# A change to a kernel

A Trainium2 kernel in Tile. Each change is traced through the code before it is run; then its result is given, and at the end why.

## The inputs

From the reference program:

~~~python
D_MODEL = 1024
BATCH = 1
SEQ = 512
DEPTH = 2
N_MIXERS = 2
D_FF = 2816
CONV_WIDTH = 3
MLSTM_HEADS = 4
MLSTM_QK_DIM = D_MODEL // 2 // MLSTM_HEADS
MLSTM_V_DIM = D_MODEL // MLSTM_HEADS
MLSTM_CHUNK = 64
MLSTM_IN_DIM = 2 * MLSTM_HEADS * MLSTM_QK_DIM + 2 * MLSTM_HEADS * MLSTM_V_DIM + 2 * MLSTM_HEADS
NORM_EPS = 1e-6
kernel_name = "hybrid_shortconv_mlstm_macaron"
_drawn_inputs = setup_inputs
def setup_inputs(seed: int = 0) -> dict:
    key = jax.random.key(seed)
    ks = jax.random.split(key, 20)
    D, F = D_MODEL, D_FF
    n_conv = (DEPTH + 1) // 2
    n_ml = DEPTH // 2
    nrm = lambda k, shape, scale: jax.random.normal(k, shape, jnp.float32) * scale
    forget_bias = jnp.linspace(3.0, 6.0, MLSTM_HEADS, dtype=jnp.float32)
    b_gates = jnp.concatenate([
        nrm(ks[10], (n_ml, MLSTM_HEADS), 0.1),
        forget_bias[None, :] + nrm(ks[11], (n_ml, MLSTM_HEADS), 0.1)], axis=-1)
    return {
        "x": nrm(ks[0], (BATCH, SEQ, D), 1.0),
        "norm_g": 1.0 + nrm(ks[1], (DEPTH, 3, D), 0.02),
        "ffn_w_gate": nrm(ks[2], (DEPTH, 2, D, F), D ** -0.5),
        "ffn_w_up": nrm(ks[3], (DEPTH, 2, D, F), D ** -0.5),
        "ffn_w_down": nrm(ks[4], (DEPTH, 2, F, D), F ** -0.5),
        "conv_w_in": nrm(ks[5], (n_conv, D, 3 * D), D ** -0.5),
        "conv_w": nrm(ks[6], (n_conv, CONV_WIDTH, D), CONV_WIDTH ** -0.5),
        "conv_w_out": nrm(ks[7], (n_conv, D, D), D ** -0.5),
        "mlstm_w_in": nrm(ks[8], (n_ml, D, MLSTM_IN_DIM), D ** -0.5),
        "mlstm_b_gates": b_gates,
        "mlstm_head_norm": 1.0 + nrm(ks[12], (n_ml, MLSTM_HEADS, MLSTM_V_DIM), 0.02),
        "mlstm_w_out": nrm(ks[9], (n_ml, D, D), D ** -0.5),
        "final_norm_g": 1.0 + nrm(ks[13], (D,), 0.02),
    }
def setup_inputs(seed=0):
    import zlib
    import numpy as np
    out = dict(_drawn_inputs(seed))
    spreads = {}
    factors = {}
    for name, (base, spread) in spreads.items():
        noise = np.random.default_rng([zlib.crc32(name.encode()), seed]).standard_normal(out[name].shape)
        drawn = base * np.exp(spread * noise) if base else spread * noise
        out[name] = __import__('jax').numpy.asarray(drawn.astype(out[name].dtype))
    for name, factor in factors.items():
        out[name] = (out[name] * factor).astype(out[name].dtype)
    return out
~~~

## The kernel

This version passes the check below. Parts that the changes do not touch are left out, as marked.

~~~python
from contextlib import ExitStack
import concourse.bass as bass
import concourse.tile as tile
from concourse import mybir
from concourse._compat import with_exitstack
F32 = mybir.dt.float32
F32R = mybir.dt.float32r
I32 = mybir.dt.int32
AF = mybir.ActivationFunctionType
ALU = mybir.AluOpType
P = 128
S = 512
NT = S // P
D = 1024
KD = D // P
FF = 2816
NF = FF // P
NH = 4
DQK = 128
DV = 256
EPS = 1e-6
CB = 8
VW = DV + 2
VP = (NH * DV + 8) // 3
C_G = 0
C_CW = 48
C_HN = 72
C_BG = 80
C_END = 88
WARM = 18
START = [
# ... lines 32 to 34 left out
NU = NF // 2
GROUPS = ((0, 4), (4, 8), (8, NU))
NG = len(GROUPS) - 1
NLAST = 2 * (NU - GROUPS[NG][0])
HT = S // 2
KH = KD // 2
@with_exitstack
def trunk_kernel(ctx: ExitStack, tc: tile.TileContext, a: dict, out: bass.AP):
    nc = tc.nc
    PSUM = bass.MemoryType.PSUM
    const = ctx.enter_context(tc.tile_pool(name="const", bufs=1))
    resp = ctx.enter_context(tc.tile_pool(name="resp", bufs=1))
    xp = ctx.enter_context(tc.tile_pool(name="xp", bufs=1))
    blkp = ctx.enter_context(tc.tile_pool(name="blkp", bufs=31))
    rawp = ctx.enter_context(tc.tile_pool(name="rawp", bufs=1))
    wp = ctx.enter_context(tc.tile_pool(name="wp", bufs=4))
    tmp = ctx.enter_context(tc.tile_pool(name="tmp", bufs=2))
    sml = ctx.enter_context(tc.tile_pool(name="sml", bufs=2))
    mmp = ctx.enter_context(tc.tile_pool(name="mmp", bufs=6, space=PSUM))
    smp = ctx.enter_context(tc.tile_pool(name="smp", bufs=2, space=PSUM))
    prm = const.tile([P, C_END], F32, name="prm")
    ident = const.tile([P, P], F32, name="ident")
    tri = const.tile([P, P], F32, name="tri")
    ones = const.tile([P, P], F32, name="ones")
    avg = const.tile([P, 1], F32, name="avg")
    onesr = const.tile([P, P], F32R, name="onesr")
    def gcol(idx, d):
        return prm[:, C_G + idx * KD + d : C_G + idx * KD + d + 1]
    def f32(t):
        return t.bitcast(F32)
    stream = []
    def plain(ap):
        stream.append((None, [ap]))
    def steps(u0, u1):
        at = {"s3": 0, "11": 1, "s2": 5, "12": 6, "s5": 9, "22": 10, "s4": 11}
        first = {"11": 0, "s3": 1, "12": 2, "s2": 5, "s5": 7, "22": 9, "s4": 10}
        second = {"11": 3, "s3": 4, "12": 6, "s2": 8, "s5": 16, "22": 17, "s4": 18}
        start = (
            {"11": 0, "s3": 1, "12": 3, "s2": 5, "s5": 7, "22": 9, "s4": 10},
            {"11": 2, "s3": 4, "12": 6, "s2": 8, "s5": 11, "22": 12, "s4": 13},
        )
        before = {"s5": 2, "22": 3, "s4": 5}
        last = {"s3": 0, "11": 1, "s2": 4, "12": 6, "s5": 7, "22": 8, "s4": 9}
        order = []
        for u in range(u0, u1):
            p = dict(at)
            if u0 == 2:
                p = dict(start[u - 2])
                order += [(v, u, k) for k, v in p.items()]
                continue
            if u == u0:
                p = dict(first)
            elif u == u0 + 1:
                p = {k: v - 7 for k, v in second.items()}
            if u == u1 - 1:
                p = dict(last)
            if u == u1 - 2:
                p.update({k: v + 7 for k, v in before.items()})
            order += [(7 * (u - u0) + v, u, k) for k, v in p.items()]
        return [(u, k) for _, u, k in sorted(order)]
    DOWN = [(u, k) for k in ("11", "s3", "12", "s2", "s5", "s4", "22") for u in range(2)]
    def fast_units(w, key, order):
        for u, k in order:
            b11, b12, b21, b22 = (w[u, n] for n in range(4))
            x, y = ("x", *key, u), ("y", *key, u)
            stream.append({
                "s3": (x, [b22, b12]), "s2": (x, [b11]), "22": (x, [b21]),
                "11": (y, [b11]), "s5": (y, [b12]), "12": ("one", [b21]), "s4": ("one", [b22]),
            }[k])
    for l in range(2):
        for j in range(2):
            for g, (u0, u1) in enumerate(GROUPS):
                if (l, j, g) == (0, 0, 0):
                    for n in range(4):
                        plain(a["w_gu"][l, j, 0, n])
                    for n in (0, 2, 1, 3):
                        plain(a["w_gu"][l, j, 1, n])
                    u0 = 2
                fast_units(a["w_gu"][l, j], (l, j), steps(u0, u1))
                if g < NG:
                    fast_units(a["w_dn"][l, j, g], (l, j, g), DOWN)
                else:
                    for c in range(NLAST):
                        plain(a["w_last"][c] if (l, j) == (1, 1) else a["w_down"][l, j, c])
            if j == 0 and l == 0:
                fast_units(a["c_in"], ("conv",), steps(0, 6))
                for d in range(KD):
                    plain((a["c_out"][d]))
            if j == 0 and l == 1:
                O = lambda *ii: [a["m_o"][i] for i in ii]
                QK = lambda h: [a["m_qk"][h], a["m_qk"][4 + h]]
                V = lambda p: [a["m_v"][p, c] for c in range(4)]
                for ap in (
                    V(0) + O(0, 1) + QK(0) + QK(1) + QK(2) + V(1)
                    + O(2, 3) + V(2) + QK(3) + O(4, 5) + O(6, 7)
                ):
                    plain(ap)
                for d in range(KD):
                    plain(a["m_out"][d])
    loaded = []
    pos = {"chunk": -1, "left": 0, "plain": 0}
    LOOK = 3
    RAW = {"rx": 3, "ry": 2, "rz": 2}
    chains = {}
    def raw_tile(tag, n):
        return rawp.tile([P, CB * P], F32, tag=tag, bufs=RAW[tag], name=f"{tag}{n}")
    def fetch():
        n = len(loaded)
        key, aps = stream[n]
        w = aps[0].shape[-1]
        if key is None or key == "one":
            if key:
                tag = "rz"
            else:
                if n < 8:
                    tag = ("rx", "ry", "ry", "rz")[n - 4]
                else:
                    tag = ("rz", "rx", "rz", "rx", "rx")[pos["plain"] % 5]
                    pos["plain"] += 1
            raw = raw_tile(tag, n)[:, :w]
            nc.sync.dma_start(raw, aps[0])
        else:
            if key not in chains:
                chains[key] = raw_tile("r" + key[0], n)
                nc.sync.dma_start(chains[key], aps[0])
# ... lines 160 to 163 left out
        wh = wp.tile([P, CB * P], F32R, tag="wh", name=f"wh{n}")[:, :w]
        wl = wp.tile([P, CB * P], F32R, tag="wl", name=f"wl{n}")[:, :w]
        nc.scalar.copy(wh, raw)
        nc.vector.tensor_tensor(wl, raw, f32(wh), op=ALU.subtract)
        loaded.append((wh, wl))
    first = {}
    def fetch_half(n, hf):
        if hf == 0:
            first[n] = raw_tile(("rx", "rx", "rz", "rz")[n], n)
        hs = slice(hf * S, hf * S + S)
        first[n, hf] = first[n][:, hs]
        nc.sync.dma_start(first[n, hf], stream[n][1][0][:, hs])
    def next_chunk():
        pos["chunk"] += 1
        while len(loaded) < min(len(stream), pos["chunk"] + 1 + LOOK):
            fetch()
        return loaded[pos["chunk"]]
    def next_block():
        if pos["left"] == 0:
            pos["cur"] = next_chunk()
            pos["left"] = CB
        b = CB - pos["left"]
        pos["left"] -= 1
        wh, wl = pos["cur"]
        return wh[:, b * P : (b + 1) * P], wl[:, b * P : (b + 1) * P]
    def mm3(ps, lh, ll, rh, rl, first, last):
        nc.tensor.matmul(ps, lhsT=lh, rhs=rh, start=first, stop=False)
        nc.tensor.matmul(ps, lhsT=lh, rhs=rl, start=False, stop=False)
        nc.tensor.matmul(ps, lhsT=ll, rhs=rh, start=False, stop=last)
    def group(ps, hs, ls, n):
        for k in range(n):
            wh, wl = next_block()
            mm3(ps, wh, wl, hs[k], ls[k], k == 0, k == n - 1)
    def blk(name, p=P, n=S):
        return blkp.tile([P, 516], F32, tag="blk", name=name)[:p, :n]
    def split(src, name, n=S, p=P):
        h = blkp.tile([P, 516], F32R, tag="blk", name=f"{name}h")[:p, :n]
        l = blkp.tile([P, 516], F32R, tag="blk", name=f"{name}l")[:p, :n]
        nc.scalar.copy(h, src)
        nc.vector.tensor_tensor(l, src, f32(h), op=ALU.subtract)
        return h, l
    def rsqrt(y, t, xm, x, n=None):
        nc.vector.tensor_scalar(
            t.bitcast(I32), x.bitcast(I32), 1, None, op0=ALU.arith_shift_right
        )
        nc.vector.tensor_scalar(
            y.bitcast(I32), t.bitcast(I32), -1.0, float(0x5F3759DF), op0=ALU.mult, op1=ALU.add
        )
        nc.vector.tensor_scalar_mul(xm, x, -0.5)
        for _ in range(3):
            nc.vector.tensor_tensor(t, y, y, op=ALU.mult)
            nc.vector.tensor_tensor(t, t, xm, op=ALU.mult)
            nc.vector.scalar_tensor_tensor(y, t, 1.5, y, op0=ALU.add, op1=ALU.mult)
    def rsqrt_small(x, n, name):
        y, t, xm = (
            sml.tile([P, n], F32, tag=f"rs_{k}", name=f"{name}_{k}") for k in "ytm"
        )
        rsqrt(y, t, xm, x)
        return y
    class Norm:
        def __init__(self, idx):
            self.idx = idx
            self.xh, self.xl = [None] * KD, [None] * KD
            self.xg = [None] * KD
            self.ss = None
            self.sp = {}
        def operands(self):
            self.xhl = [xp.tile([P, KD, S], F32R, tag=f"x{x}", name=f"x{x}{self.idx}") for x in "hl"]
        def scaled(self, d):
            h = res[d]
            g = gcol(self.idx, d)
            if d == 0:
                self.operands()
            xh, xl = (x[:, d, :] for x in self.xhl)
            nc.scalar.activation(xh, h, AF.Copy, scale=g)
            nc.vector.scalar_tensor_tensor(
                xl, h, g, f32(xh), op0=ALU.mult, op1=ALU.subtract
            )
            self.xh[d], self.xl[d] = xh, xl
        def gained(self, d):
            self.xg[d] = blk(f"xg{self.idx}_{d}")
            nc.scalar.activation(
                self.xg[d], res[d], AF.Copy, scale=gcol(self.idx, d)
            )
        def kept(self, d, n=S):
            if d == 0:
                self.operands()
            xh, xl = (x[:, d, :n] for x in self.xhl)
            nc.scalar.copy(xh, self.xg[d][:, :n])
            nc.vector.tensor_tensor(xl, self.xg[d][:, :n], f32(xh), op=ALU.subtract)
            self.xh[d], self.xl[d] = xh, xl
        def pair(self, kb, which):
            if (kb, which) not in self.sp:
                self.sp[kb, which] = [
                    blkp.tile([P, 516], F32R, tag="blk", name=f"s{which}{x}{self.idx}_{kb}")[:, :S]
                    .rearrange("p (a t) -> p a t", a=2)
                    for x in "hl"
                ]
            return self.sp[kb, which]
        def between_tokens(self, kb):
            x = self.xg[kb]
            s = tmp.tile([P, S], F32, tag="sq", name=f"s3_{self.idx}_{kb}")[:, :HT]
            nc.vector.tensor_tensor(s, x[:, :HT], x[:, HT:], op=ALU.subtract)
            h, l = (t[:, kb, HT:] for t in self.xhl)
            nc.scalar.copy(h, s)
            nc.vector.tensor_tensor(l, s, f32(h), op=ALU.subtract)
        def between_features(self, kb):
            x, y = self.xg[kb], self.xg[kb + KH]
            s = tmp.tile([P, S], F32, tag="t1", name=f"s5_{self.idx}_{kb}")
            s = s.rearrange("p (a t) -> p a t", a=2)
            q = tmp.tile([P, S], F32, tag="t2", name=f"s4_{self.idx}_{kb}")[:, :HT]
            nc.vector.tensor_tensor(s[:, 0, :], y[:, HT:], x[:, HT:], op=ALU.subtract)
            nc.vector.scalar_tensor_tensor(
                s[:, 1, :], s[:, 0, :], -1.0, x[:, :HT], op0=ALU.mult, op1=ALU.subtract
            )
            nc.vector.scalar_tensor_tensor(
                q, s[:, 1, :], -1.0, y[:, :HT], op0=ALU.mult, op1=ALU.subtract
            )
            h, l = self.pair(kb, 0)
            nc.scalar.copy(h, s)
            nc.vector.tensor_tensor(l, s, f32(h), op=ALU.subtract)
            h, l = (t[:, kb % 2, :] for t in self.pair(kb // 2, 1))
            nc.scalar.copy(h, q)
            nc.vector.tensor_tensor(l, q, f32(h), op=ALU.subtract)
        def operand(self, name, kb):
            if name in ("11", "12", "22", "s3"):
                d = kb + (name[1] == "2") * KH
                ts = slice(HT, S) if name in ("22", "s3") else slice(0, HT)
                return [x[:, d, ts] for x in self.xhl]
            if name == "s4":
                return [t[:, kb % 2, :] for t in self.pair(kb // 2, 1)]
            return [t[:, int(name == "s2"), :] for t in self.pair(kb, 0)]
        def feed(self, d):
            self.scaled(d)
            self.square(d)
        def feed_fast(self, d):
            self.gained(d)
            if d < KH:
                self.kept(d, HT)
                self.between_tokens(d)
            else:
                self.kept(d)
                self.between_features(d - KH)
            self.square(d)
        def square(self, d):
            h = res[d]
            if d == 0:
                self.ss = sml.tile([P, S], F32, tag="ss", bufs=1, name=f"ss{self.idx}")
                nc.scalar.activation(self.ss, h, AF.Square)
            else:
                if self.idx == 0:
                    sq = blk(f"sq0_{d}")
                else:
                    sq = tmp.tile([P, S], F32, tag="sq", name=f"sq{self.idx}_{d}")
                nc.scalar.activation(sq, h, AF.Square)
                nc.vector.tensor_tensor(self.ss, self.ss, sq, op=ALU.add)
        def stats(self):
            n = self.idx
            ps = smp.tile([P, 512], F32, tag="sm", name=f"st{n}")
            for t in range(NT):
                nc.tensor.matmul(
                    ps[:, t : t + 1], lhsT=self.ss[:, t * P : (t + 1) * P], rhs=avg,
                    start=True, stop=True,
                )
            x, y, xm = (
                sml.tile([P, NT], F32, tag=f"st_{k}", bufs=1, name=f"st{k}{n}") for k in "xtm"
            )
            self.rcol = sml.tile([P, NT], F32, tag="rcol", bufs=1, name=f"rcol{n}")
            nc.vector.tensor_scalar_add(x, ps[:, :NT], EPS)
            rsqrt(self.rcol, y, xm, x)
            rh = sml.tile([P, NT], F32R, tag="st_h", bufs=1, name=f"sth{n}")
            nc.vector.tensor_copy(rh, self.rcol)
            nc.vector.tensor_tensor(xm, self.rcol, f32(rh), op=ALU.subtract)
            dh = tmp.tile([P, NT, P], F32R, tag="t1", name=f"dh{n}")
            dl = tmp.tile([P, NT, P], F32R, tag="t2", name=f"dl{n}")
            nc.vector.tensor_tensor(
                dh, ident[:, None, :].to_broadcast([P, NT, P]),
                f32(rh)[:, :, None].to_broadcast([P, NT, P]), op=ALU.mult,
            )
            for t in range(NT):
                nc.scalar.activation(dl[:, t, :], ident, AF.Copy, scale=xm[:, t : t + 1])
            pb = smp.tile([P, 512], F32, tag="sm", name=f"sb{n}")
            nc.tensor.matmul(pb, lhsT=onesr, rhs=dh.rearrange("p n c -> p (n c)"), start=True, stop=False)
            nc.tensor.matmul(pb, lhsT=onesr, rhs=dl.rearrange("p n c -> p (n c)"), start=False, stop=True)
            self.rb = sml.tile([P, S], F32, tag="rb", bufs=1, name=f"rb{n}")
            nc.scalar.copy(self.rb, pb)
    def psum(name):
        return mmp.tile([P, 512], F32, tag="mm", name=name)
    def fast_product(ps, src, name, first=False, last=False):
        wh, wl = next_chunk()
        for kb in range(KH):
            xh, xl = src.operand(name, kb)
            for f in range(2):
                o = ps[:, f * HT : (f + 1) * HT]
                c = slice((kb * 2 + f) * P, (kb * 2 + f + 1) * P)
                st = first and kb == 0 and f == 0
                en = last and kb == KH - 1
                nc.tensor.matmul(o, lhsT=wh[:, c], rhs=xh, start=st, stop=False, skip_group_check=True)
                nc.tensor.matmul(o, lhsT=wh[:, c], rhs=xl, start=False, stop=False, skip_group_check=True)
                nc.tensor.matmul(o, lhsT=wl[:, c], rhs=xh, start=False, stop=en, skip_group_check=True)
    def two(t):
        return t.rearrange("p (f t) -> p f t", f=2)
    def tok(pt, n):
        return pt[:, :, n * HT : (n + 1) * HT]
    def spread(r, n):
        return r[:, None, n * HT : (n + 1) * HT].to_broadcast([P, 2, HT])
    def quad(units, tag, u, k, src):
        s = units.setdefault(u, {"done": []})
        s["done"].append(k)
        def bank(x):
            s[x] = psum(f"{x}{tag}_{u}")
        def kept(x, ps, t):
            s[x] = tmp.tile([P, S], F32, tag=t, name=f"{x}{tag}_{u}")
            nc.scalar.copy(s[x], ps)
        if k == "s3":
            bank("B")
            fast_product(s["B"], src, k, first=True)
            kept("p7", s["B"], "sq")
        elif k == "11":
            bank("A")
            fast_product(s["A"], src, k, first=True)
            kept("s1", s["A"], "t1")
        elif k == "12":
            bank("C")
            fast_product(s["C"], src, k, first=True, last=True)
            nc.vector.tensor_tensor(s["s1"], s["C"], s["s1"], op=ALU.add)
        elif k == "s2":
            fast_product(s["A"], src, k)
            kept("u2", s["A"], "t2")
        elif k == "s5":
            fast_product(s["A"], src, k)
            nc.vector.scalar_tensor_tensor(
                s["p7"], s["A"], -1.0, s["p7"], op0=ALU.mult, op1=ALU.subtract
            )
        elif k == "22":
            fast_product(s["B"], src, k, last=True)
            nc.vector.tensor_tensor(s["u2"], s["B"], s["u2"], op=ALU.add)
        elif k == "s4":
            fast_product(s["A"], src, k, last=True)
        return s
    def ffn(tag, norm, nxt):
        ph, pl = [None] * NF, [None] * NF
        turned = [0]
        def rb(n):
            return spread(norm.rb, n)
        def gate(g, n):
            nc.vector.tensor_tensor(two(g), two(g), rb(n), op=ALU.mult)
            nc.scalar.activation(g, g, AF.Silu)
            nc.vector.scalar_tensor_tensor(
                two(g), two(g), 0.5, rb(n), op0=ALU.mult, op1=ALU.mult
            )
        units, pts = {}, {}
        def hidden(u):
            if u not in pts:
                pts[u] = sml.tile([P, 2, 516], F32, tag="pt", bufs=4, name=f"pt{tag}_{u}")[:, :, :S]
        class Down:
            def __init__(self, g):
                self.u0 = GROUPS[g][0]
                self.sp = {}
            def part(self, i, n, m):
                return tok(pts[self.u0 + 2 * n + i], m)
            def split(self, name, i, src):
                self.sp[name, i] = [
                    two(blkp.tile([P, 516], F32R, tag="blk", name=f"d{name}{x}{tag}_{self.u0}_{i}")[:, :S])
                    for x in "hl"
                ]
                h, l = self.sp[name, i]
                nc.scalar.copy(h, src)
                nc.vector.tensor_tensor(l, src, f32(h), op=ALU.subtract)
            def early(self, i):
                a11, a21 = self.part(i, 0, 0), self.part(i, 0, 1)
                self.split("11", i, a11)
                s = two(tmp.tile([P, S], F32, tag="sq", name=f"d3{tag}_{self.u0}_{i}"))
                nc.vector.tensor_tensor(s, a11, a21, op=ALU.subtract)
                self.split("s3", i, s)
            def make(self, name):
                for i in range(2):
# ... lines 441 to 450 left out
                    self.split(name, i, {"s2": p, "s5": q, "12": r, "s4": r, "22": z}[name])
            def operand(self, name, kb):
                return [x[:, kb % 2, :] for x in self.sp[name, kb // 2]]
        def down(g, src):
            s = {}
            def add(u, n, m, ps, op):
                d = 4 * u + 2 * n
                o = resz[:, d : d + 2, m * HT : m * HT + HT]
                if op == ALU.add:
                    nc.vector.tensor_tensor(o, two(ps), o, op=op)
                else:
                    nc.vector.tensor_tensor(o, o, two(ps), op=op)
# ... lines 463 to 494 left out
        def inner(u, f, G, U):
            hidden(u)
            gs = blk(f"gs{tag}_{u}_{f}")
            nc.vector.tensor_tensor(gs, G, norm.rb, op=ALU.mult)
            nc.scalar.activation(gs, gs, AF.Silu)
            nc.vector.scalar_tensor_tensor(gs, gs, 0.5, norm.rb, op0=ALU.mult, op1=ALU.mult)
            nc.vector.tensor_tensor(pts[u][:, f, :], U, gs, op=ALU.mult)
# ... lines 502 to 533 left out
        def turn(d):
            tp = smp.tile([P, 512], F32, tag="sm", name=f"rt{d}")
            for t in range(NT):
                nc.tensor.transpose(
                    out=tp[:, t * P : (t + 1) * P], in_=res[d][:, t * P : (t + 1) * P],
                    identity=ident,
                )
            nc.scalar.copy(res[d], tp)
        for g, (u0, u1) in enumerate(GROUPS):
# ... lines 543 to 565 left out
            for d in range(KD):
                Y = psum(f"Y{tag}_{d}")
# ... lines 568 to 570 left out
    def finish(norm, ph, pl, k0):
        W = D // 2
        xl = xp.tile([P, KD, W], F32, tag="xl", name="gz")
# ... lines 574 to 579 left out
        def wide(y):
            return y.rearrange("p (d c) -> p d c", c=P)
        ss = sml.tile([P, NT, 3], F32, tag="fss", bufs=1, name="fss")
        def product(y, t, k, w):
            wh, wl = w
            kk = (k % 2) * W
            ts = slice(t * P, (t + 1) * P)
            mm3(
                y, ph[k][:, ts], pl[k][:, ts], wh[:, kk : kk + W], wl[:, kk : kk + W],
                k == k0, k == NF - 1,
            )
        def gather(hf, t, y):
            o = z[hf][t]
            zo = wide(zg[:, t, :]) if hf else o
            sq = wide(tmp.tile([P, S], F32, tag="sq", name=f"fsq{hf}_{t}"))
# ... lines 595 to 610 left out
        def store(t):
            xm, y0, t1 = (
                sml.tile([P, 1], F32, tag=f"rl_{k}", name=f"rl{k}{t}") for k in "xyt"
# ... lines 614 to 629 left out
        for hf in range(2):
            Y = [psum(f"Yl{hf}_{t}") for t in range(NT)]
            LATE = NLAST // 2 if hf else 0
# ... lines 633 to 646 left out
    def conv_mixer(norm, nxt):
        ph, pl = [None] * KD, [None] * KD
        units, conv, u = {}, {}, {}
        kinds = [("c", 0), ("c", 1), ("b", 0), ("c", 2), ("c", 3), ("b", 1)]
        def wide(name):
            return sml.tile([P, 2, 516], F32, tag="pt", bufs=4, name=name)
        def gated(n, j, k, s):
            if k == "12":
                nc.vector.tensor_tensor(two(s["s1"]), two(s["s1"]), spread(rb2, 0), op=ALU.mult)
            if k == "22":
                nc.vector.tensor_tensor(two(s["u2"]), two(s["u2"]), spread(rb2, 1), op=ALU.mult)
# ... lines 658 to 679 left out
        def times(n, j, k, s):
# ... lines 681 to 684 left out
            if k == "s4":
                v = two(tmp.tile([P, S], F32, tag="t1", name=f"b{j}"))
                nc.vector.scalar_tensor_tensor(
                    v, two(s[x]), -1.0, spread(norm.rb, t), op0=ALU.mult, op1=ALU.mult
                )
            else:
                nc.vector.tensor_tensor(v, v, spread(norm.rb, t), op=ALU.mult)
            o = tok(conv[2 * j + c], t)
            nc.vector.tensor_tensor(o, o, v, op=ALU.mult)
            if len(s["done"]) == 7:
                for i in range(4):
                    n = 4 * j + i
                    ph[n], pl[n] = split(conv[2 * j + i // 2][:, i % 2, :], f"cp_{n}")
        for n, k in steps(0, 6):
            s = quad(units, "v", n, k, norm)
            if n == 0 and k == "12":
                norm.stats()
                rb2 = blk("rb2")
                nc.vector.tensor_tensor(rb2, norm.rb, norm.rb, op=ALU.mult)
            if k in ("12", "22", "s5", "s4"):
                kind, j = kinds[n]
                (gated if kind == "c" else times)(n, j, k, s)
        for d in range(KD):
            Y = psum(f"CY_{d}")
            group(Y, ph, pl, KD)
            nc.vector.tensor_tensor(res[d], Y, res[d], op=ALU.add)
            nxt(d)
    def mlstm_mixer(norm, nxt):
        xh, xl = norm.xh, norm.xl
        sig, sgs = [None] * 8, [None]
        ph, pl = [None] * 8, [None] * 8
        vh, vl = [], []
        for n in range(2 * NT):
            if n < 3:
                pair = sml.tile([P, 2, 2, VW], F32R, tag="pt", bufs=4, name=f"v{n}")
                pair = [pair[:, i, :, :] for i in range(2)]
            else:
                pair = [
                    blkp.tile([P, 2, VW], F32R, tag="blk", name=f"v{x}{n}") for x in "hl"
                ]
            vh.append(pair[0])
            vl.append(pair[1])
        for n in range(2 * NT):
            nc.gpsimd.memset(f32(vh[n])[:, :, DV : DV + 1], 1.0)
            nc.gpsimd.memset(f32(vh[n])[:, :, DV + 1 :], 0.0)
            nc.gpsimd.memset(f32(vl[n])[:, :, DV:], 0.0)
        def values(piece):
            V = [psum(f"V{piece}_{t}") for t in range(NT)]
            for c in range(4):
                wh, wl = next_chunk()
                if piece == 0 and c == 2:
                    norm.stats()
                for t in range(NT):
                    ts = slice(t * P, (t + 1) * P)
                    for kk in range(2):
                        k = 2 * c + kk
                        rs = slice(kk * VP, kk * VP + VP)
                        mm3(
                            V[t][:, :VP], xh[k][:, ts], xl[k][:, ts], wh[:, rs], wl[:, rs],
                            k == 0, k == KD - 1,
                        )
            return V
        def values_out(piece, V):
            for t in range(NT):
                r = norm.rcol[:, t : t + 1]
                lo = piece * VP - 8
                for hd in range(NH):
                    b, e = max(lo, hd * DV, 0), min(lo + VP, (hd + 1) * DV)
                    if b >= e:
                        continue
                    src = V[t][:, b - lo : e - lo]
                    n, cs = (hd // 2) * NT + t, slice(b - hd * DV, e - hd * DV)
                    h, l = vh[n][:, hd % 2, cs], vl[n][:, hd % 2, cs]
                    nc.scalar.activation(h, src, AF.Copy, scale=r)
                    nc.vector.scalar_tensor_tensor(
                        l, src, r, f32(h), op0=ALU.mult, op1=ALU.subtract
                    )
        def osig(*ii):
            fins = []
            for i in ii:
                O = psum(f"O_{i}")
                group(O, xh, xl, KD)
                fins.append((i, O))
            return fins
        def osig_out(fins):
            for i, O in fins:
                o1 = tmp.tile([P, S], F32, tag="t1", name=f"o1_{i}")
                if i % 2 == 0:
                    sgs[0] = rawp.tile([P, 2, S], F32, tag="ry", bufs=RAW["ry"], name=f"sg_{i}")
                sg = sgs[0][:, i % 2, :]
                nc.vector.tensor_tensor(o1, O, norm.rb, op=ALU.mult)
                nc.scalar.activation(sg, o1, AF.Sigmoid)
                sig[i] = sg
        V0 = values(0)
        O01 = osig(0, 1)
        z = sml.tile([P, NT, 8], F32, tag="z", bufs=1, name="z")
        for t in range(NT):
# ... lines 782 to 788 left out
        def sm16(name):
            return sml.tile([P, NT, NH], F32, tag=name, bufs=1, name=name)
        e, q, lf, s2 = sm16("lg_e"), sm16("lg_q"), sm16("lg_f"), sm16("lg_s")
# ... lines 792 to 796 left out
        nc.vector.tensor_tensor(s2, e, e, op=ALU.mult)
# ... lines 798 to 801 left out
        nc.vector.tensor_tensor(q, q, s2, op=ALU.mult)
        nc.vector.scalar_tensor_tensor(q, q, 2.0, e, op0=ALU.add, op1=ALU.mult)
        nc.vector.scalar_tensor_tensor(lf, zf, 0.0, q, op0=ALU.min, op1=ALU.subtract)
        Mx = cols = sel = ar = mr = None
        def gate_rows():
            nonlocal Mx, sel, ar, mr
            rows = {}
            for nm, src in (("ig", zi), ("lfr", lf)):
                rp = smp.tile([P, 512], F32, tag="sm", name=f"rp_{nm}")
                for t in range(NT):
                    nc.tensor.matmul(
                        rp[0:NH, t * P : (t + 1) * P], lhsT=src[:, t, :], rhs=ident,
                        start=True, stop=True,
                    )
                rows[nm] = blk(nm, NH)
                nc.scalar.copy(rows[nm], rp[0:NH, :])
            ig, lfr = rows["ig"], rows["lfr"]
            Fc, Mx, row1 = (blk(x, NH) for x in ("Fc", "Mx", "row1"))
            pt = sml.tile([P, 2, 516], F32, tag="pt", bufs=4, name="armr")
            ar, mr = pt[:NH, 0, :S], pt[:NH, 1, :S]
            nc.gpsimd.memset(row1, 1.0)
            sel = blkp.tile([P, 516], F32R, tag="blk", name="sel")[:NH, :S]
            sel = sel.rearrange("p (h c) -> p h c", h=NH)
            for h in range(NH):
                nc.gpsimd.affine_select(
                    out=sel[:, h, :], in_=ones[0:NH, :], compare_op=ALU.is_equal, fill=0.0,
                    base=-h, pattern=[[0, P]], channel_multiplier=1,
                )
            nc.vector.tensor_tensor_scan(Fc, row1, lfr, 0.0, op0=ALU.mult, op1=ALU.add)
            nc.vector.tensor_tensor(ar, ig, Fc, op=ALU.subtract)
            nc.vector.tensor_tensor_scan(Mx, ar, ar, 0.0, op0=ALU.max, op1=ALU.max)
            nc.vector.tensor_tensor_scan(mr, lfr, ig, 0.0, op0=ALU.add, op1=ALU.max)
            nc.scalar.activation(mr, mr, AF.Exp, scale=-1.0)
            Mx = split(Mx, "Mx", p=NH)
        def gate_columns():
            nonlocal cols
            cp = smp.tile([P, 512], F32, tag="sm", name="cp")
            for n, src in enumerate((ar, mr)):
                for t in range(NT):
                    c0 = n * 16 + t * NH
                    nc.tensor.matmul(
                        cp[:, c0 : c0 + NH], lhsT=src[:, t * P : (t + 1) * P],
                        rhs=ident[0:NH, 0:NH], start=True, stop=True,
                    )
            cols = sml.tile([P, 2, NT, NH], F32, tag="cols", bufs=1, name="cols")
            nc.vector.tensor_copy(
                cols, cp[:, :32].rearrange("p (n t h) -> p n t h", n=2, h=NH)
            )
        def qk(hd, between=None):
            o = []
            for nm, sc in (("q", 1.0), ("k", DQK ** -0.5)):
                Q = psum(f"{nm}{hd}")
                group(Q, xh, xl, KD)
                if nm == "q" and between:
                    between()
                q1 = tmp.tile([P, S], F32, tag="t2", name=f"{nm}s{hd}")
                nc.vector.scalar_tensor_tensor(
                    q1, Q, sc, norm.rb, op0=ALU.mult, op1=ALU.mult
                )
                o.append(split(q1, f"{nm}{hd}"))
            return o
        def scores(hd, qs):
            (qh, ql), (kh, kl) = qs
            mb = smp.tile([P, 512], F32, tag="sm", name=f"mb{hd}")
            nc.tensor.matmul(mb, lhsT=sel[:, hd, :], rhs=Mx[0], start=True, stop=False)
            nc.tensor.matmul(mb, lhsT=sel[:, hd, :], rhs=Mx[1], start=False, stop=True)
            mbs = tmp.tile([P, S], F32, tag="sq", name=f"mbs{hd}")
            nc.scalar.copy(mbs, mb)
            big = [
                [blkp.tile([P, 516], F32R, tag="blk", name=f"P{x}{hd}_{n}") for n in range(3)]
                for x in "hl"
            ]
            where = [(0, 0), (1, 0), (2, 0), (1, 384)]
            PT = []
            for j in range(NT):
                n = S - j * P
                js = slice(j * P, (j + 1) * P)
                ps = psum(f"S{hd}_{j}")[:, :n]
                mm3(ps, kh[:, js], kl[:, js], qh[:, j * P :], ql[:, j * P :], True, True)
                w = tmp.tile([P, S], F32, tag="t1", name=f"w{hd}_{j}")[:, :n]
                nc.vector.tensor_scalar(
                    w, mbs[:, j * P :], cols[:, 0, j, hd : hd + 1], 0.0,
                    op0=ALU.subtract, op1=ALU.max,
                )
                nc.scalar.activation(w, w, AF.Exp, scale=-1.0)
                nc.vector.tensor_tensor(w[:, :P], w[:, :P], tri, op=ALU.mult)
                nc.vector.tensor_tensor(w, ps, w, op=ALU.mult)
                b, c0 = where[j]
                h, l = big[0][b][:, c0 : c0 + n], big[1][b][:, c0 : c0 + n]
                nc.scalar.copy(h, w)
                nc.vector.tensor_tensor(l, w, f32(h), op=ALU.subtract)
                PT.append((h, l))
            return PT
        def attend(hd, PT):
            hf, hh = hd // 2, hd % 2
            ss = sml.tile([P, NT], F32, tag="hss", name=f"hss{hd}")
            hq = []
            for i in range(NT):
                ps = psum(f"N{hd}_{i}")
                for j in range(i + 1):
                    cs = slice((i - j) * P, (i - j + 1) * P)
                    mm3(
                        ps[:, :VW], PT[j][0][:, cs], PT[j][1][:, cs],
                        vh[hf * NT + j][:, hh, :], vl[hf * NT + j][:, hh, :], j == 0, j == i,
                    )
                dn = sml.tile([P, 1], F32, tag="dn", name=f"dn{hd}_{i}")
                den = ps[:, DV : DV + 1]
                nc.vector.tensor_scalar_max(dn, den, cols[:, 1, i, hd : hd + 1])
                nc.vector.scalar_tensor_tensor(
                    dn, den, -1.0, dn, op0=ALU.mult, op1=ALU.max
                )
                nc.vector.reciprocal(dn, dn)
                if i % 2 == 0:
                    cur = blk(f"hq{hd}_{i}").rearrange("p (a v) -> p a v", a=2)
                hqi = cur[:, i % 2, :]
                nc.vector.tensor_scalar_mul(hqi, ps[:, :DV], dn)
                sq = tmp.tile([P, S], F32, tag="sq", name=f"hsq{hd}_{i}")
                nc.scalar.activation(
                    sq[:, :DV], hqi, AF.Square, accum_out=ss[:, i : i + 1]
                )
                hq.append(hqi)
            ms = sml.tile([P, NT], F32, tag="ms", name=f"hms{hd}")
            nc.vector.tensor_scalar(ms, ss, 1.0 / DV, EPS, op0=ALU.mult, op1=ALU.add)
            rs = rsqrt_small(ms, NT, f"hrs{hd}")
            for i in range(NT):
                nc.vector.tensor_scalar_mul(hq[i], hq[i], rs[:, i : i + 1])
            return hq
        def turn(hd, hq):
            for c in range(2):
                vc = hd * 2 + c
                tp = smp.tile([P, 512], F32, tag="sm", name=f"T{hd}_{c}")
                for i in range(NT):
                    nc.tensor.transpose(
                        out=tp[:, i * P : (i + 1) * P],
                        in_=hq[i][:, c * P : (c + 1) * P],
                        identity=ident,
                    )
                o = tmp.tile([P, S], F32, tag="t2", name=f"ho{hd}_{c}")
                nc.vector.scalar_tensor_tensor(
                    o, tp, prm[:, C_HN + vc : C_HN + vc + 1], sig[vc],
                    op0=ALU.mult, op1=ALU.mult,
                )
                ph[vc], pl[vc] = split(o, f"mp{vc}")
        qs, PT, hq = {}, {}, {}
        def first_scores():
            gate_columns()
            PT[0] = scores(0, qs[0])
        qs[0] = qk(0)
        qs[1] = qk(1)
        gate_rows()
        qs[2] = qk(2, first_scores)
        hq[0] = attend(0, PT[0])
        values_out(1, values(1))
        PT[1] = scores(1, qs[1])
        turn(0, hq[0])
        osig_out(osig(2, 3))
        hq[1] = attend(1, PT[1])
        values_out(2, values(2))
        PT[2] = scores(2, qs[2])
        turn(1, hq[1])
        qs[3] = qk(3)
        hq[2] = attend(2, PT[2])
        osig_out(osig(4, 5))
        PT[3] = scores(3, qs[3])
        turn(2, hq[2])
        osig_out(osig(6, 7))
        hq[3] = attend(3, PT[3])
        def out_part(Y, blocks, ks):
            for k in ks:
                wh, wl = blocks[k]
                mm3(Y, wh, wl, ph[k], pl[k], k == 0, k == KD - 1)
        Y0 = psum("MY_0")
        b0 = [next_block() for _ in range(KD)]
        out_part(Y0, b0, range(6))
        Y1 = psum("MY_1")
        b1 = [next_block() for _ in range(KD)]
        out_part(Y1, b1, range(6))
        turn(3, hq[3])
        for d in range(KD):
            if d == 0:
                Y = Y0
                out_part(Y, b0, range(6, 8))
            elif d == 1:
                Y = Y1
                out_part(Y, b1, range(6, 8))
            else:
                Y = psum(f"MY_{d}")
                group(Y, ph, pl, KD)
            nc.vector.tensor_tensor(res[d], Y, res[d], op=ALU.add)
            nxt(d)
    resz = resp.tile([P, KD, S], F32, name="res")
# ... lines 993 to 1006 left out
    warm = sml.tile([P, 1], F32, tag="warm", bufs=1, name="warm")
    nc.scalar.activation(warm, ones[:, 0:1], AF.Silu)
    wps = smp.tile([P, 512], F32, tag="sm", name="wps")
    for _ in range(WARM):
        nc.tensor.matmul(wps[:, :P], lhsT=onesr, rhs=onesr, start=True, stop=True)
    for step in START:
        if isinstance(step, int):
            nc.sync.dma_start(res[step], a["xT"][step])
        else:
            fetch_half(*step)
    for step in START:
        if isinstance(step, int):
            n[0].scaled(step)
            if step:
                n[0].square(step - 1)
        else:
            first[step] = split(first[step], "fw{}{}".format(*step))
    n[0].square(KD - 1)
    loaded += [None] * 4
    pos["chunk"] = 3
    ffn("a", n[0], n[1].feed_fast)
    conv_mixer(n[1], n[2].feed_fast)
    ffn("b", n[2], n[3].feed_fast)
    ffn("c", n[3], n[4].feed)
    mlstm_mixer(n[4], n[5].feed_fast)
    ffn("d", n[5], None)
def kernel(
    x, norm_g, ffn_w_gate, ffn_w_up, ffn_w_down, conv_w_in, conv_w, conv_w_out,
    mlstm_w_in, mlstm_b_gates, mlstm_head_norm, mlstm_w_out, final_norm_g,
):
    import numpy as np
    import concourse.bacc as bacc
    from concourse.bass_utils import run_bass_kernel_spmd
    def c(t):
        return np.ascontiguousarray(t, dtype=np.float32)
    def cols(w, n):
        return c(np.asarray(w).reshape(KD, P, n, P).transpose(2, 1, 0, 3)).reshape(n, P, CB * P)
    def quarters(w):
        w = np.asarray(w).reshape(2, 2, 2, KH, P, NU, 2, P)
        return w.transpose(0, 1, 5, 2, 4, 3, 6, 7).reshape(2, 2, NU, 2, P, CB * P)
    ND = GROUPS[NG][0] // 4
    def downs(w):
        w = np.asarray(w)[:, :, : ND * 8 * P].reshape(2, 2, ND, 2, KH, P, 2, 2, 2, P)
        return c(w.transpose(0, 1, 2, 6, 3, 7, 5, 4, 8, 9)).reshape(2, 2, ND, 2, 4, P, CB * P)
    def rest(w):
        w = np.asarray(w)[:, :, ND * 8 * P :].reshape(2, 2, NLAST, P, KD, P).transpose(0, 1, 4, 2, 3, 5)
        w = w.reshape(2, 2, NLAST, CB, P, P).transpose(0, 1, 2, 4, 3, 5)
        return c(w).reshape(2, 2, NLAST, P, CB * P)
    cw = np.asarray(conv_w_in)[0].reshape(2, KH, P, 3, KD, P).transpose(0, 2, 1, 3, 4, 5)
    def cq(*halves):
        return np.stack(
            [cw[r, :, :, p, i : i + 2, :].reshape(P, CB * P) for r in range(2) for p, i in halves]
        )
    cg = [cq((1, 2 * j), (2, 2 * j)) for j in range(4)]
    cb = [cq((0, 4 * j), (0, 4 * j + 2)) for j in range(2)]
    cin = np.stack([cg[0], cg[1], cb[0], cg[2], cg[3], cb[1]])
    mw = np.asarray(mlstm_w_in)[0]
    mv = np.concatenate([mw[:, 3072:3080], mw[:, 1024:2048]], axis=1)
    mv = mv.reshape(4, 2, P, 3, VP).transpose(3, 0, 2, 1, 4)
    prm = np.concatenate(
        [
            np.asarray(norm_g).reshape(6 * KD, P).T,
            np.asarray(conv_w)[0].reshape(3 * KD, P).T,
            np.asarray(mlstm_head_norm)[0].reshape(8, P).T,
            np.broadcast_to(np.asarray(mlstm_b_gates)[0][None, :], (P, 8)),
        ],
        axis=1,
    )
    wl = np.asarray(ffn_w_down)[1, 1, -NLAST * P :]
    wl = wl.reshape(NLAST // 2, 2, P, 2, D // 2).transpose(3, 0, 2, 1, 4)
    gate, up = quarters(ffn_w_gate), quarters(ffn_w_up)
    ins = {
        "xT": c(np.asarray(x)[0].T).reshape(KD, P, S),
        "prm": c(prm),
        "w_gu": c(np.stack([gate, up], axis=4)).reshape(2, 2, NU, 4, P, CB * P),
        "w_dn": downs(ffn_w_down),
        "w_down": rest(ffn_w_down),
        "w_last": c(wl).reshape(NLAST, P, D),
        "g_last": c(np.broadcast_to(np.asarray(final_norm_g)[None, :], (P, D))),
        "c_in": c(cin),
        "c_out": cols(np.asarray(conv_w_out)[0], KD),
        "m_qk": cols(mw[:, 0:1024], 8),
        "m_v": c(mv).reshape(3, 4, P, 2 * VP),
        "m_o": cols(mw[:, 2048:3072], 8),
        "m_out": cols(np.asarray(mlstm_w_out)[0], KD),
    }
    nc = bacc.Bacc("TRN2", target_bir_lowering=False, num_devices=1)
    arrays, aps = {}, {}
    for name, arr in ins.items():
        arrays[f"in_{name}"] = arr
        aps[name] = nc.dram_tensor(
            f"in_{name}", arr.shape, mybir.dt.from_np(arr.dtype), kind="ExternalInput"
        ).ap()
    out = nc.dram_tensor("out_y", (S, D), F32, kind="ExternalOutput").ap()
    with tile.TileContext(nc) as tc:
        trunk_kernel(tc, aps, out)
    r = run_bass_kernel_spmd(nc, [arrays], core_ids=[0])
    return np.ascontiguousarray(np.asarray(r.results[0]["out_y"]).reshape(1, S, D))
~~~

## The check

Each version is built for the chip and then run in the instruction-level simulator with its race detector on. The run must end, and the outputs must be finite and agree with the reference within bounds. A version can fail by a data race, a semaphore race, a deadlock, NaN or inf, wrong values, a read of memory that it has not written, or a refusal by the build. The simulator fills memory that was never written with NaN and refuses most reads of bytes that still belong to an earlier tile. Tile gives a tile its slot at its first write; tiles of one tag take their slots in the order in which the code first writes them, while other ready work may be reordered; a deadlock over slots is found when the kernel is built.

## Change 1, to the kernel above

~~~diff
--- before.py
+++ after.py
@@ -70,16 +70,16 @@
         first = {"11": 0, "s3": 1, "12": 2, "s2": 5, "s5": 7, "22": 9, "s4": 10}
         second = {"11": 3, "s3": 4, "12": 6, "s2": 8, "s5": 16, "22": 17, "s4": 18}
         start = (
-            {"11": 0, "s3": 1, "12": 3, "s2": 5, "s5": 7, "22": 9, "s4": 10},
-            {"11": 2, "s3": 4, "12": 6, "s2": 8, "s5": 11, "22": 12, "s4": 13},
+            {"11": 0, "s3": 1, "12": 2, "s2": 5, "s5": 7, "22": 9, "s4": 10},
+            {"11": 3, "s3": 4, "12": 6, "s2": 8, "s5": 11, "22": 12, "s4": 13},
         )
         before = {"s5": 2, "22": 3, "s4": 5}
         last = {"s3": 0, "11": 1, "s2": 4, "12": 6, "s5": 7, "22": 8, "s4": 9}
         order = []
         for u in range(u0, u1):
             p = dict(at)
-            if u0 == 2:
-                p = dict(start[u - 2])
+            if u1 == u0 + 2:
+                p = dict(start[u - u0])
                 order += [(v, u, k) for k, v in p.items()]
                 continue
             if u == u0:
@@ -122,11 +122,10 @@
                     plain((a["c_out"][d]))
             if j == 0 and l == 1:
                 O = lambda *ii: [a["m_o"][i] for i in ii]
-                QK = lambda h: [a["m_qk"][h], a["m_qk"][4 + h]]
                 V = lambda p: [a["m_v"][p, c] for c in range(4)]
+                fast_units(a["m_qk"], ("mqk",), steps(0, 2))
                 for ap in (
-                    V(0) + O(0, 1) + QK(0) + QK(1) + QK(2) + V(1)
-                    + O(2, 3) + V(2) + QK(3) + O(4, 5) + O(6, 7)
+                    V(0) + O(0, 1) + O(2, 3) + V(1) + O(4, 5) + V(2) + O(6, 7)
                 ):
                     plain(ap)
                 for d in range(KD):
@@ -227,6 +226,7 @@
             self.xg = [None] * KD
             self.ss = None
             self.sp = {}
+            self.s3 = None
         def operands(self):
             self.xhl = [xp.tile([P, KD, S], F32R, tag=f"x{x}", name=f"x{x}{self.idx}") for x in "hl"]
         def scaled(self, d):
@@ -264,7 +264,7 @@
             x = self.xg[kb]
             s = tmp.tile([P, S], F32, tag="sq", name=f"s3_{self.idx}_{kb}")[:, :HT]
             nc.vector.tensor_tensor(s, x[:, :HT], x[:, HT:], op=ALU.subtract)
-            h, l = (t[:, kb, HT:] for t in self.xhl)
+            h, l = (t[:, kb, HT:] for t in self.xhl) if self.s3 is None else self.s3[kb]
             nc.scalar.copy(h, s)
             nc.vector.tensor_tensor(l, s, f32(h), op=ALU.subtract)
         def between_features(self, kb):
@@ -286,6 +286,8 @@
             nc.scalar.copy(h, q)
             nc.vector.tensor_tensor(l, q, f32(h), op=ALU.subtract)
         def operand(self, name, kb):
+            if name == "s3" and self.s3 is not None:
+                return self.s3[kb]
             if name in ("11", "12", "22", "s3"):
                 d = kb + (name[1] == "2") * KH
                 ts = slice(HT, S) if name in ("22", "s3") else slice(0, HT)
@@ -293,8 +295,21 @@
             if name == "s4":
                 return [t[:, kb % 2, :] for t in self.pair(kb // 2, 1)]
             return [t[:, int(name == "s2"), :] for t in self.pair(kb, 0)]
-        def feed(self, d):
-            self.scaled(d)
+        def feed_both(self, d):
+            self.gained(d)
+            self.kept(d)
+            if d == 0:
+                s3 = [
+                    sml.tile([P, 2, 516], F32R, tag="pt", bufs=4, name=f"s3{x}{self.idx}")[:, :, :S]
+                    for x in "hl"
+                ]
+                self.s3 = [
+                    [t[:, kb // 2, kb % 2 * HT : kb % 2 * HT + HT] for t in s3] for kb in range(KH)
+                ]
+            if d < KH:
+                self.between_tokens(d)
+            else:
+                self.between_features(d - KH)
             self.square(d)
         def feed_fast(self, d):
             self.gained(d)
@@ -728,12 +743,31 @@
             nc.gpsimd.memset(f32(vh[n])[:, :, DV : DV + 1], 1.0)
             nc.gpsimd.memset(f32(vh[n])[:, :, DV + 1 :], 0.0)
             nc.gpsimd.memset(f32(vl[n])[:, :, DV:], 0.0)
+        units, qf, kf = {}, {}, {}
+        def projected(n, k, s):
+            x, dst, t, sc = {
+                "12": ("s1", qf, 0, 1.0), "22": ("u2", qf, 1, 1.0),
+                "s5": ("p7", kf, 1, DQK ** -0.5), "s4": ("A", kf, 0, -(DQK ** -0.5)),
+            }[k]
+            ts = slice(t * HT, t * HT + HT)
+            for f in range(2):
+                hd = 2 * n + f
+                if hd not in dst:
+                    dst[hd] = blk(f"{'q' if dst is qf else 'k'}f{hd}")
+                nc.vector.scalar_tensor_tensor(
+                    dst[hd][:, ts], s[x][:, f * HT : f * HT + HT], sc, norm.rb[:, ts],
+                    op0=ALU.mult, op1=ALU.mult,
+                )
+        for n, k in steps(0, 2):
+            s = quad(units, "q", n, k, norm)
+            if n == 0 and k == "12":
+                norm.stats()
+            if k in ("12", "22", "s5", "s4"):
+                projected(n, k, s)
         def values(piece):
             V = [psum(f"V{piece}_{t}") for t in range(NT)]
             for c in range(4):
                 wh, wl = next_chunk()
-                if piece == 0 and c == 2:
-                    norm.stats()
                 for t in range(NT):
                     ts = slice(t * P, (t + 1) * P)
                     for kk in range(2):
@@ -847,21 +881,9 @@
             nc.vector.tensor_copy(
                 cols, cp[:, :32].rearrange("p (n t h) -> p n t h", n=2, h=NH)
             )
-        def qk(hd, between=None):
-            o = []
-            for nm, sc in (("q", 1.0), ("k", DQK ** -0.5)):
-                Q = psum(f"{nm}{hd}")
-                group(Q, xh, xl, KD)
-                if nm == "q" and between:
-                    between()
-                q1 = tmp.tile([P, S], F32, tag="t2", name=f"{nm}s{hd}")
-                nc.vector.scalar_tensor_tensor(
-                    q1, Q, sc, norm.rb, op0=ALU.mult, op1=ALU.mult
-                )
-                o.append(split(q1, f"{nm}{hd}"))
-            return o
-        def scores(hd, qs):
-            (qh, ql), (kh, kl) = qs
+        def scores(hd):
+            qh, ql = split(qf[hd], f"q{hd}")
+            kh, kl = split(kf[hd], f"k{hd}")
             mb = smp.tile([P, 512], F32, tag="sm", name=f"mb{hd}")
             nc.tensor.matmul(mb, lhsT=sel[:, hd, :], rhs=Mx[0], start=True, stop=False)
             nc.tensor.matmul(mb, lhsT=sel[:, hd, :], rhs=Mx[1], start=False, stop=True)
@@ -942,27 +964,23 @@
                     op0=ALU.mult, op1=ALU.mult,
                 )
                 ph[vc], pl[vc] = split(o, f"mp{vc}")
-        qs, PT, hq = {}, {}, {}
-        def first_scores():
-            gate_columns()
-            PT[0] = scores(0, qs[0])
-        qs[0] = qk(0)
-        qs[1] = qk(1)
+        PT, hq = {}, {}
         gate_rows()
-        qs[2] = qk(2, first_scores)
+        O23 = osig(2, 3)
+        gate_columns()
+        osig_out(O23)
+        PT[0] = scores(0)
+        values_out(1, values(1))
         hq[0] = attend(0, PT[0])
-        values_out(1, values(1))
-        PT[1] = scores(1, qs[1])
+        PT[1] = scores(1)
         turn(0, hq[0])
-        osig_out(osig(2, 3))
+        osig_out(osig(4, 5))
         hq[1] = attend(1, PT[1])
+        PT[2] = scores(2)
+        turn(1, hq[1])
         values_out(2, values(2))
-        PT[2] = scores(2, qs[2])
-        turn(1, hq[1])
-        qs[3] = qk(3)
         hq[2] = attend(2, PT[2])
-        osig_out(osig(4, 5))
-        PT[3] = scores(3, qs[3])
+        PT[3] = scores(3)
         turn(2, hq[2])
         osig_out(osig(6, 7))
         hq[3] = attend(3, PT[3])
@@ -1027,7 +1045,7 @@
     ffn("a", n[0], n[1].feed_fast)
     conv_mixer(n[1], n[2].feed_fast)
     ffn("b", n[2], n[3].feed_fast)
-    ffn("c", n[3], n[4].feed)
+    ffn("c", n[3], n[4].feed_both)
     mlstm_mixer(n[4], n[5].feed_fast)
     ffn("d", n[5], None)
 def kernel(
@@ -1085,7 +1103,9 @@
         "g_last": c(np.broadcast_to(np.asarray(final_norm_g)[None, :], (P, D))),
         "c_in": c(cin),
         "c_out": cols(np.asarray(conv_w_out)[0], KD),
-        "m_qk": cols(mw[:, 0:1024], 8),
+        "m_qk": c(
+            mw[:, 0:1024].reshape(2, KH, P, 2, 2, 2, P).transpose(4, 0, 3, 2, 1, 5, 6)
+        ).reshape(2, 4, P, CB * P),
         "m_v": c(mv).reshape(3, 4, P, 2 * VP),
         "m_o": cols(mw[:, 2048:3072], 8),
         "m_out": cols(np.asarray(mlstm_w_out)[0], KD),
~~~

### Trace

1. The diff, hunk by hunk.
- `steps`: start table swaps positions 2 and 3; the table now applies when `u1 == u0 + 2`, indexed `u - u0`.
- Stream: q/k weights go through `fast_units(a["m_qk"], ("mqk",), steps(0, 2))` (tags rx, ry, rz, wh, wl); the plain list is reordered.
- `Norm`: new `self.s3`; `between_tokens` and `operand("s3")` use it.
- `feed_both` replaces `feed`: `gained`, `kept`, two "pt" tiles [P,2,516] F32R, `pair` tiles ("blk"), temporaries "sq", "t1", "t2".
- `mlstm_mixer`: `quad` over two units (banks "mm"), `projected` writes `qf`/`kf` ("blk"); `norm.stats()` moves here.
- `qk` removed; `scores` splits `qf`, `kf`; the schedule is reordered.
- Host: `m_qk` becomes [2,4,P,1024].

2. Order of steps. `steps(0,2)` sorts to 0:11, 0:s3, 0:12, 1:11, 1:s3, 0:s2, 1:12, 0:s5, 1:s2, 0:22, 0:s4, 1:s5, 1:22, 1:s4. The only two-unit ranges are (0,2) and (2,4); GROUPS give widths 4, 4, 3 and conv 6. Per unit, chain x runs s3, s2, 22 and chain y runs 11, s5, as before. The consumer side of (2,4) in `ffn` is left out. Stream and mixer both call `steps(0,2)`, so 14 chunks match 14 products. After them the plain order V0, O01, O23, V1, O45, V2, O67 equals the new call order.

3. Algebra and layout. `mw[:, :1024]` reshapes to (r, kb, p, q/k, u, f, c); the transpose (4,0,3,2,1,5,6) gives (u, r, q/k, p, kb, f, c). So b11, b12 are q, k for the first feature half, and b21, b22 for the second. Head = 2u+f, matching `hd = 2 * n + f`. s1 = x11·b11 + x12·b21 is q on tokens 0..255 (t=0). u2 after "22" is q on tokens 256..511. "s5" gives k for t=1 from `p7`. "s4" uses a negative scale at t=0, the same sign as conv's `two(s[x]), -1.0`. The chain arithmetic in `fetch` is left out. `kept(d)` now writes the full 512 columns, and s3 goes elsewhere, so `xh`, `xl` stay whole for `values` and `osig`. `self.s3[kb]` is written by `between_tokens(kb)` for kb 0..3 before any product reads it.

4. Is `norm.rb` written before it is read? `if n == 0 and k == "12": norm.stats()` precedes `projected` in the same trip, the first trip that projects. Closed.

5. Tags "t1" and "t2" (bufs 2) around stats. At 0:12 one "t1" slot holds s1_0, and `dh` takes the other; `dl` finds "t2" free. `dh` is released after the `pb` matmul, so s1_1 follows. s1_0 is released by `projected`. "sq" holds p7_0 until step 8 and p7_1 from step 5: two slots, enough. "mm" peaks at A0, B0, C0, A1, B1 and then C1, within 6.

6. Tag "pt", `bufs=4`, is the place that gains tiles. `feed_both(0)` creates two "pt" tiles, s3h and s3l, first written by `between_tokens(0)` inside the last loop of `ffn("c")`:
```
for d in range(KD):
    Y = psum(f"Y{tag}_{d}")
```
The last group is units 8, 9, 10, three `pts` tiles. The body that splits them into `ph`, `pl` is left out. `finish` uses `ph[k]`, `pl[k]` as matmul operands, and `split` makes "blk" tiles, which suggests these `pts` are released before the d loop. No finding rests on this.

7. "pt" inside the mixer. The first lines allocate `v0`, `v1`, `v2` with `tag="pt"` and write them at once:
```
for n in range(2 * NT):
    nc.gpsimd.memset(f32(vh[n])[:, :, DV : DV + 1], 1.0)
```
First-write order for the tag is s3h, s3l, v0, v1, v2, later `armr`. With 4 slots, s3h, s3l, v0, v1 fill them; v2 needs one s3 tile released. The last reader of s3 is `fast_product(s["B"], src, "s3")` at step 5 (1:s3). Does 1:s3 depend on the memset of v2? Directly, no: the products read `xhl`, s3 and weights. The tag order matters for "blk": v3..v7 (10 tiles, h and l) are first written by memsets issued after v2's, and every later "blk" tile is first written after them. The memsets of vh3.. are different tiles from v2 and could be reordered as ready work. Even if held behind v2, steps 1 to 5 need "blk" only in `projected(0,"12")`. 1:11 needs a "t1" slot, which `dh` frees without "blk"; the product of 1:s3 needs bank B1 and its weight chunk. The cycle does not close. Afterwards v0, v1, v2 and `armr` make exactly 4.

8. Tag "blk", `bufs=31`, during the projection. Live: v3..v7 are 10 tiles, held to the attends. `pair(kb,0)` for kb 0..3 is 8 tiles, read until 1:s5 (step 12). `pair(0..1,1)` is 4 tiles, read until 1:s4. `xg` tiles are released by the end of the feed. `qf0,1` at step 3, `qf2,3` at 7, `kf0,1` at 8: 10+12+6 = 28. `kf2,3` at step 12 gives at most 30. During the feed, `ph`/`pl` of 6 chunks (12), up to 5 `xg` and growing pairs stay under 31, as in `feed_fast`.

9. "blk" afterwards. Base: 10 v + 8 q/k = 18. `gate_rows`: ig, lfr, Fc, Mx, row1, sel, Mxh, Mxl gives 26, then 3 stay: 21. `scores(0)`: four splits free qf0, kf0, net 23, plus 6 big is 29; after it 25. `attend(0)`: 27, then 21. `scores(1)`: 29, then 25. `turn(0)`: +4, −2 = 27. `attend(1)`: 29, then big and v3 leave: 21. `scores(2)`: 29, 25; `turn(1)`: 27 (peak 29); `attend(2)`: 29, 23; `scores(3)`: 23+2+6 = 31 at most, sel and Mx free before big. The peak fits.

10. Tag "ry", `RAW["ry"] = 2`, shared by y chains and the `sg` tiles. `osig_out` writes `sg_i` for even i as an "ry" tile; `sig[vc]` is read in `turn(hd)` for vc = 2hd, 2hd+1. The old order was sg_0, `turn(0)`, then `osig_out(osig(2,3))`. The new order: sg_0 (the call for O01 is in left-out lines), sg_2 by `osig_out(O23)`, `turn(0)` frees sg_0, then sg_4, `turn(1)` frees sg_2, `turn(2)`, sg_6. At most two are live. Plain fetches use only rz and rx. Y chains of mqk end at 1:s5. With `LOOK = 3`, ffn d's first "11" chunk is fetched during `m_out` chunk 5, after `turn(3)`. No third holder.

11. Other reads. `values_out(1)` covers value columns 336..680 and precedes `attend(0)` and `attend(1)`; piece 2 (680..1024) precedes `attend(2)`, which needs 512..768. `gate_columns` precedes `scores(0)`. O23 holds 2 "mm" banks until `osig_out`, which needs only "t1" and "ry". `projected` reads one PSUM tensor at most, on VectorE.

12. Weighing. No fault follows from the printed lines. The riskiest new access is the memset of v2 as fifth "pt" tile; the s3 product at step 5 of `steps(0,2)` releases s3h and s3l without depending on it. The "blk" margin of step 9 is thin, and part of `ffn` is unseen. The forecast is a pass, with a slot deadlock as the main alternative.

Verdict before the run: it passes the check (chance of passing: 66 in 100).

### Result

The version passed the check.

## Why change 1 passed

A near version deadlocked:

~~~text
DeadlockException: Deadlock detected!
Tile dh4_13835 (needed by I-13837, InstTensorTensor from kernel.py::354) is waiting for a slot of tag 't1' of pool 'tmp' (bufs=2); all of that tag's slots are held by s1q_0_13710, s1q_1_13776.
Tile u2q_1_14013 (needed by I-14014, InstTensorCopy from kernel.py::392) is waiting for a slot of tag 't2' of pool 'tmp' (bufs=2); all of that tag's slots are held by dl4_13836, u2q_0_13912.
Tile rx398_14304 (needed by I-14305, InstDMACopy from kernel.py::154) is waiting for a slot of tag 'rx' of pool 'rawp' (bufs=3); all of that tag's slots are held by rx393_14147, rx394_14183, rx396_14243.
[cut]
~~~

From that version to this one:

~~~diff
--- before.py
+++ after.py
@@ -71,6 +71,6 @@
         second = {"11": 3, "s3": 4, "12": 6, "s2": 8, "s5": 16, "22": 17, "s4": 18}
         start = (
-            {"11": 0, "s3": 1, "12": 3, "s2": 5, "s5": 7, "22": 9, "s4": 10},
-            {"11": 2, "s3": 4, "12": 6, "s2": 8, "s5": 11, "22": 12, "s4": 13},
+            {"11": 0, "s3": 1, "12": 2, "s2": 5, "s5": 7, "22": 9, "s4": 10},
+            {"11": 3, "s3": 4, "12": 6, "s2": 8, "s5": 11, "22": 12, "s4": 13},
         )
         before = {"s5": 2, "22": 3, "s4": 5}
~~~

The tightest place is tag "t1" of `tmp`, `bufs=2`. `norm.stats()` now runs inside the q/k loop at `if n == 0 and k == "12":` and needs a "t1" slot for `dh`. Each `kept("s1", s["A"], "t1")` holds a slot until `projected(n, "12")` reads it, and that instruction also reads `norm.rb`, which is built from `dh`. The rule comes from the code and the check's slot order: at most one `s1` tile may be first written before `dh`.

The `start` table keeps this. With `"12": 2` for unit 0 and `"11": 3` for unit 1, the order is s1q_0, `dh`, s1q_1.

The near version had `"12": 3` and `"11": 2`, so s1q_0 and s1q_1 took both slots first. The message says so: dh4_13835 waits for 't1', held by s1q_0_13710 and s1q_1_13776, and by the code both need `rb` to be released. The 't2' wait follows, since dl4_13836 is freed only by the second `pb` matmul, behind the one reading `dh`; the 'rx' wait is likely downstream too.

The old table also stood in the passing kernel, but served only units (2,4) of the first `ffn`, whose `stats()` call is left out and likely comes earlier. The pass is a simulator result; the chip is not run.

The trace in hindsight. Step 5 decided it, resting on the order sorted in step 2: one "t1" slot for s1_0, the other for `dh`. It did not tie this to the swapped table entries, and step 12 ranked the v2 memset as riskiest instead.

Step 10 is false in "Plain fetches use only rz and rx": for `n < 8` the tag comes from `("rx", "ry", "ry", "rz")`, so chunks 5 and 6 use "ry". These lie long before the mixer.

Steps 2, 3, 6, 10 and the feed count in step 8 rested on left-out lines. The result settles, for the simulator, the "pt" doubts of steps 6 and 7 and the "blk" margin of step 9.

To carry over. When a call such as `stats()` moves into an interleaved product loop, sort the step table by hand and count, for each tag the call allocates from, the tiles first written before it whose release needs its result; that count must stay below `bufs`.
